# A change to a kernel

A Trainium2 kernel in raw Bass. Each change is traced through the code before it is run; then its result is given, and at the end why.

## The inputs

From the reference program:

~~~python
D_MODEL = 1024
BATCH = 1
SEQ = 512
DEPTH = 2
HEAD_DIM = 64
D_MIX = D_MODEL
DN_HEADS = 6
DN_WIDTH = DN_HEADS * HEAD_DIM
FX_HEADS = 6
FX_WIDTH = FX_HEADS * HEAD_DIM
POOL_GROUPS = 4
POOL_WIDTH = D_MIX - DN_WIDTH - FX_WIDTH
POOL_GROUP_DIM = POOL_WIDTH // POOL_GROUPS
POOL_WINDOWS = (2, 4, 8, 16)
CONV_WIDTH = 4
DN_CHUNK = 64
FX_BLOCK = 128
D_FF = 2816
N_EXPERTS = 8
TOP_K = 2
D_FF_EXPERT = 1536
N_DENSE = (DEPTH + 1) // 2
N_MOE = DEPTH // 2
EPS = 1e-6
N_IN = 4 * DN_WIDTH + 2 * DN_HEADS + 3 * FX_WIDTH + FX_HEADS + POOL_WIDTH
F32 = jnp.float32
DEPTH_2 = 1
CHUNK = 64
N_MEM = 256
A_HEADS = 8
A_HEAD_DIM = 64
A_WIDTH = A_HEADS * A_HEAD_DIM
DECAY_LORA = 64
AAA_LORA = 64
GATE_LORA = 128
LNX_EPS = 64e-5
B_BLOCKS = 8
B_WIDTH = 512
B_BLOCK_DIM = B_WIDTH // B_BLOCKS
B_CONV = 4
LRU_C = 8.0
X_HEADS = 4
X_HEAD_DIM = D_MODEL // X_HEADS
FFN_CONV = 3
NORM_EPS = 1e-6
RWKV_COLS = 3 * A_WIDTH + DECAY_LORA + AAA_LORA + GATE_LORA
_drawn_inputs = setup_inputs
def setup_inputs(seed=0):
    out = dict(first_inputs(seed))
    for name, value in second_inputs(seed + 1).items():
        if name != "x":
            out[name + "_2"] = value
    return out
def setup_inputs(seed=0):
    import zlib
    import numpy as np
    out = dict(_drawn_inputs(seed))
    spreads = {}
    factors = {'fx_qnorm': 3.849,
     'fx_knorm': 3.444,
     'b_in_2': 2.725,
     'k_k_2': 8.0,
     'k_a_2': 3.254,
     'lnx_g_2': 4.09,
     'lnx_b_2': 8.0,
     'conv_b_b_2': 3.892,
     'b_rg_a_2': 8.0,
     'b_rg_x_2': 8.0,
     'norm_x_g_2': 8.0,
     'norm_mem_g_2': 7.849,
     'ffn_conv_b_2': 33.618,
     'norm_ffn_g_2': 8.0}
    for name, (base, spread) in spreads.items():
        noise = np.random.default_rng([zlib.crc32(name.encode()), seed]).standard_normal(out[name].shape)
        drawn = base * np.exp(spread * noise) if base else spread * noise
        out[name] = __import__('jax').numpy.asarray(drawn.astype(out[name].dtype))
    for name, factor in factors.items():
        out[name] = (out[name] * factor).astype(out[name].dtype)
    return out
~~~

## The kernel

This version passes the check below. Parts that the changes do not touch are left out, as marked.

~~~python
import math
from contextlib import ExitStack
import concourse.bass as bass
from concourse import mybir
F32 = mybir.dt.float32
F32R = mybir.dt.float32r
ALU = mybir.AluOpType
ACT = mybir.ActivationFunctionType
AX = mybir.AxisListType
P = 128
T = 512
D = 1024
DT = D // P
TT = T // P
HD = 64
CH = 64
NCH = T // CH
EPS = 1e-6
BANK = 512
# ... lines 20 to 24 left out
        self.columns = {}
# ... lines 26 to 31 left out
    for _ in range(n):
        pe.transpose(out, m.ident[:, :], m.ident[:, :])
class Phase(ExitStack):
# ... lines 35 to 37 left out
    def sb(self, name, shape, dt=F32):
        self.tensors += 1
        return self.enter_context(self.nc.sbuf_tensor(f"{self.what}_{self.tensors}_{name}", shape, dt))
    def banks(self, n=8):
        return self.enter_context(self.nc.psum_tensor(f"{self.what}_psum", [P, n, BANK], F32))
    def sem(self, name):
        s = self.m.free_sems.pop() if self.m.free_sems else self.nc.alloc_semaphore(f"{name}_{self.what}_{len(self.sems)}")
        self.sems.append(s)
        return s
# ... lines 47 to 58 left out
        self.start, self.first_tap, self.taps, self.squares, self.sums = start, first_tap, taps, squares, sums
# ... lines 60 to 63 left out
    rows, i = [], m.ins
# ... lines 65 to 91 left out
    rows = row_params(m)
    total = sum(len(names) * n for names, _, n, _, _ in rows)
    stages = -(-total // P)
    m.early = Early(m, EARLY_AT)
# ... lines 96 to 110 left out
        ps = ph.banks()
# ... lines 112 to 114 left out
        block = ph.enter_context(nc.Block())
        places, at = [], 0
# ... lines 117 to 127 left out
        def _(pool):
            pool.memset(stage[:, :, :], 0.0).then_inc(zeroed, 1)
            pool.memset(m.ident[:, :], 0.0).then_inc(const, 1)
            pool.memset(m.ones[:, :], 1.0).then_inc(const, 1)
            pool.memset(m.eps[:, :], EPS).then_inc(const, 1)
            pool.memset(m.pair_ones[:, :], 0.0).then_inc(const, 1)
            pool.wait_ge(const, 4)
            pool.memset(m.pair_ones[0:HD, 0:HD], 1.0).then_inc(const, 1)
            pool.memset(m.pair_ones[HD:P, HD:P], 1.0).then_inc(const, 1)
            pool.wait_ge(const, 6)
            pool.affine_select(out=m.ident[:, :], in_=m.ident[:, :], compare_op=ALU.not_equal, fill=1.0, base=0,
                               pattern=[[-1, P]], channel_multiplier=1).then_inc(const, 1)
            make_early_masks(m, pool, masked)
        @block.sync
        def _(sp):
            for t in range(TT):
                sp.dma_start(xs[:, t, :], m.ins["x"][0, t * P:(t + 1) * P, :]).then_inc(x_landed[t], 16)
            sp.wait_ge(zeroed, 1)
            for s, r, k, o, width, src in places[0::2]:
                sp.dma_start(stage[r:r + k, s, o:o + width], src).then_inc(filled, 16)
            m.early.load(sp, gate_sources(m, 0, slice(0, HALF)))
        jobs = [(m.xT[:, k, :], k, T) for k in range(DT)] + [(m.params[:, s * P:(s + 1) * P], s, P) for s in range(stages)]
        @block.tensor
        def _(pe):
            pe.wait_ge(const, 7)
            for t in range(TT):
                pe.wait_ge(x_landed[t], 16)
                for k in range(DT):
                    last = pe.transpose(ps[:, k, t * P:(t + 1) * P], xs[:, t, k * P:(k + 1) * P], m.ident[:, :])
                    if t == TT - 1:
                        last.then_inc(turned, 1)
            pe.wait_ge(filled, 16 * len(places))
            for s in range(stages):
                pe.wait_ge(copied_odd if s % 2 else copied_even, s // 2 + 1)
                pe.transpose(ps[:, s, 0:P], stage[:, s, :], m.ident[:, :]).then_inc(turned, 1)
        @block.vector
        def _(dve):
            for n in range(0, len(jobs), 2):
                dst, bank, w = jobs[n]
                dve.wait_ge(turned, n + 1)
                dve.tensor_copy(dst, ps[:, bank, 0:w]).then_inc(copied_even, 1)
        @block.scalar
        def _(act):
            act.wait_ge(zeroed, 1)
            for s, r, k, o, width, src in places[1::2]:
                act.dma_start(stage[r:r + k, s, o:o + width], src).then_inc(filled, 16)
            for n in range(1, len(jobs), 2):
                dst, bank, w = jobs[n]
                act.wait_ge(turned, n + 1)
                act.activation(dst, ps[:, bank, 0:w], ACT.Copy).then_inc(copied_odd, 1)
# ... lines 178 to 181 left out
    def __init__(self, m, ph, ps, x, gain, hi, lo, n=T, full=None, rstd=None, keep=None):
# ... lines 183 to 252 left out
        self.tiles, self.hi, self.lo = tiles, hi, lo
# ... lines 254 to 317 left out
class Early:
    def __init__(self, m, at):
        self.tile = m.nc.alloc_sbuf_tensor_at("early", [P, EARLY], F32, offset=at)
        self.landed, self.sent = m.nc.alloc_semaphore("early_landed"), 0
    def load(self, sp, sources):
        kt, width, at = sources[0].shape[1], sum(src.shape[2] for src in sources), 0
        for src in sources:
            sp.dma_start(self.view(kt, width)[:, :, at:at + src.shape[2]], src).then_inc(self.landed, 16)
            at += src.shape[2]
            self.sent += 16
# ... lines 328 to 330 left out
    def __init__(self, groups, nf, load, hi, lo, dve, act=None, kt=DT, n=T, loads=(1, 1), after=None, tiles_a_group=1):
        self.groups, self.nf, self.load, self.hi, self.lo = groups, nf, load, hi, lo
        self.dve, self.act, self.kt, self.n, self.loads = dve, act, kt, n, loads
        self.after, self.tiles_a_group = after, tiles_a_group
        self.taken, self.base, self.begin, self.needs, self.by_rows = None, None, None, None, False
        self.heads = halves_of(nf)[0]
# ... lines 337 to 343 left out
        tiles = self.half(q)
        return buffer[:, self.kt * P * tiles.start:self.kt * P * tiles.stop].rearrange("p (k n) -> p k n", k=self.kt)
def over_groups(eng, groups, body, peel=False, middle=None):
    pairs = groups // 2
# ... lines 348 to 361 left out
def dense_phase(m, make_jobs, what="dense", first=None, then=None, slot_size=SLOT):
    nc = m.nc
    with Phase(m, what) as ph:
# ... lines 365 to 367 left out
        ps = ph.banks()
        landed = [[ph.sem(f"landed{s}{q}") for q in range(2)] for s in range(2)]
        first = first and first(ph, ps[:, 7:8])
        rounded, split, full, taken = (ph.sem(s) for s in ("rounded", "split", "full", "taken"))
# ... lines 372 to 377 left out
        block = ph.enter_context(nc.Block())
        group0, land0 = [], []
        g = 0
        at = [[0, 0], [0, 0]]
# ... lines 382 to 432 left out
            def _(pool):
                first.add_up(pool)
                if aside:
                    aside.gpsimd(pool)
# ... lines 437 to 482 left out
        def _(act):
            def round_unit(j, i, k, halves=(0, 1)):
                slot, unit, land = place(j, i, k)
                act.wait_ge(full, unit + 1)
                for q in halves:
                    if q == 0 and is_early(j, i, k):
                        act.wait_ge(m.early.landed, early_landed)
# ... lines 490 to 495 left out
            def round_part(act, n):
                if n == 0:
                    act.wait_ge(m.early.landed, early_landed)
# ... lines 499 to 528 left out
        def _(pe):
# ... lines 530 to 575 left out
            for j, job in enumerate(jobs):
                def body(i, k, j=j, job=job):
# ... lines 578 to 599 left out
                    for tiles, f in [(tiles, f) for tiles in passes for f in range(job.nf)]:
# ... lines 601 to 625 left out
                        for t in tiles:
# ... lines 627 to 633 left out
                            cols = slice(at * P, (at + 1) * P)
# ... lines 635 to 649 left out
def swiglu_jobs(m, ph, ps, buffers, norm, gate, up, down, ft, first):
    hid_hi, hid_lo, s, h = buffers
    scaled, silu_done, h_done, h_rounded = (ph.sem(n) for n in ("scaled", "silu_done", "h_done", "h_rounded"))
    def load(g):
        return [k_major(gate)[:, :, bass.ds(g * P, P)], k_major(up)[:, :, bass.ds(g * P, P)]]
# ... lines 655 to 681 left out
    half = 11
# ... lines 683 to 691 left out
    m.before = persist.sb("before", [P, CH])
# ... lines 693 to 719 left out
        for half in halves:
# ... lines 721 to 723 left out
    for half in halves:
# ... lines 725 to 731 left out
        for half in halves:
# ... lines 733 to 739 left out
def chunk_phase(m, r):
    nc = m.nc
    H, pairs = r.heads, r.heads // 2
    L = 6
    with Phase(m, "chunk") as ph:
# ... lines 745 to 747 left out
        ps = ph.banks()
# ... lines 749 to 755 left out
        block = ph.enter_context(nc.Block())
        rows = lambda k: slice(k * HD, (k + 1) * HD)
        chunk = lambda t, half: slice(t * P + half * CH, t * P + (half + 1) * CH)
        cols = lambda p, k: slice(p * P + k * HD, p * P + (k + 1) * HD)
# ... lines 760 to 774 left out
        def _(pool):
            for l in range(L):
                for p in range(pairs):
                    if l == 0:
                        pool.wait_ge(formed, n_forms * p + 1)
                    else:
                        pool.wait_ge(p1_full, step_of(l - 1, p))
                    if l == 1:
                        pool.wait_ge(xt_new, p + 1)
                        pool.wait_ge(nt_swapped, p + 1)
                    pool.tensor_tensor(nb[:, p], nt[:, p], eight(m.level[:, l, :]), ALU.mult).then_inc(masked, 1)
        @block.tensor
        def _(pe):
# ... lines 788 to 800 left out
            def from_v(p):
# ... lines 802 to 805 left out
                for k, half, t in by_half:
                    last = pe.matmul(place(2, k, half, t), r.v_tok[rows(half), t, cols(p, k)], qk[rows(half), p, k, t, :],
                                     start=True, stop=True)
                last.then_inc(y_full, 1)
                for k, half, t in by_chunk:
                    last = pe.matmul(place(1, half, k, t), ak[rows(half), p, k, t, :], r.v_tok[rows(half), t, cols(p, k)],
# ... lines 812 to 871 left out
            for p in range(pairs):
# ... lines 873 to 875 left out
                for k, half, t in by_half:
                    last = pe.matmul(place(p % 2, k, half, t), r.a_tok[rows(half), t, cols(p, k)], xt[rows(half), p, k, t, :],
# ... lines 878 to 889 left out
        def _(act):
# ... lines 891 to 905 left out
            for p in range(pairs):
                act.wait_ge(w_full, p + 1)
                act.activation(by_feature(r.w_t, p), slot(p % 2), ACT.Copy).then_inc(w_kept, 1)
        @block.vector
        def _(dve):
# ... lines 911 to 916 left out
            for p in range(pairs):
                for s, done, dst, mask in ((0, raw_n, nt, m.before), (1, raw_a, ak, m.before), (2, raw_q, r.qb, m.upto),
# ... lines 919 to 924 left out
            for l in range(1, L):
                for p in range(pairs):
                    if l < L - 1:
                        dve.wait_ge(x_full, from_1(l, p))
                        dve.wait_ge(x_new, step_of(l - 1, p))
                        dve.tensor_tensor(x[:, p], x[:, p], slot(2), ALU.add).then_inc(x_new, 1)
                    dve.wait_ge(xt_full, from_1(l, p))
                    dve.wait_ge(xt_new, step_of(l - 1, p))
                    dve.tensor_tensor(xt[:, p], xt[:, p], slot(3), ALU.add).then_inc(xt_new, 1)
            for p in range(pairs):
# ... lines 935 to 988 stand in the diff
                if c == NCH - 1:
                    break
                dve.wait_ge(s_new, c + 1)
                dve.tensor_tensor(held[:, :, :], r.states[:, c], r.last[:, :, c:c + 1].to_broadcast([P, pairs, HD]),
                                  ALU.mult).then_inc(s_dec, 1)
# ... lines 994 to 1044 stand in the diff
    turned, kept = ph.sem("turned"), ph.sem("kept")
    def tensor(pe):
        for k, (src, _, tile) in enumerate(tiles):
            if k >= banks:
                pe.wait_ge(kept, k - banks + 1)
            for t in range(nt):
                last = pe.transpose(ps[:, k % banks, t * P:(t + 1) * P], src[:, tile, t * P:(t + 1) * P], m.ident[:, :])
            last.then_inc(turned, 1)
    def vector(dve):
        for k, (_, dst, tile) in enumerate(tiles):
            dve.wait_ge(turned, k + 1)
            dve.tensor_copy(dst[:, :, tile * P:(tile + 1) * P],
                            ps[:, k % banks, 0:n].rearrange("p (t n) -> p t n", t=nt)).then_inc(kept, 1)
    return Part(tensor=tensor, vector=vector)
def turn_phase(m, pairs, n=T):
    with Phase(m, "turn") as ph:
        turn = turn_part(m, ph, ph.banks(), pairs, n)
        block = ph.enter_context(m.nc.Block())
        @block.tensor
        def _(pe):
            turn.tensor(pe)
        @block.vector
        def _(dve):
            turn.vector(dve)
def plain_job(m, w, first, groups, nf, dst, hi=None, lo=None, **more):
    def load(g):
        return two_loads(k_major(w), g * (nf * P) + first, nf)
# ... lines 1072 to 1077 left out
    return Job(groups, nf, load, hi if hi is not None else m.act_hi, lo if lo is not None else m.act_lo, dve, n=more.get("n", T))
def add_job(m, w, ps, nf=2):
    def load(g):
        return two_loads(k_major(w), g * (nf * P), nf)
# ... lines 1082 to 1084 left out
    return Job(DT // nf, nf, load, m.act_hi, m.act_lo, dve)
# ... lines 1086 to 1090 left out
def woven_phase(m, what, make_groups, first, make_aside):
    nc = m.nc
    with Phase(m, what) as ph:
        raw = [m.early.view(HALF, COLS)] + [ph.sb(f"raw{s}", [P, HALF, COLS]) for s in range(1, 3)]
        w_hi = [ph.sb(f"w_hi{s}", [P, HALF, COLS], F32R) for s in range(2)]
        w_lo = [ph.sb(f"w_lo{s}", [P, HALF, COLS], F32R) for s in range(2)]
        ps = ph.banks()
# ... lines 1098 to 1100 left out
        rounded, split, full, taken = (ph.sem(s) for s in ("rounded", "split", "full", "taken"))
        part_rounded, part_split = ph.sem("part_rounded"), ph.sem("part_split")
        parts = [slice(0, P), slice(P, COLS)]
        groups = make_groups(ph, ps, norm)
        aside = make_aside(ph, ps, taken)
        block = ph.enter_context(nc.Block())
        halves = [(g, k) for g in range(len(groups)) for k in range(2)]
        N = len(halves)
        bank = lambda g: 4 * (g % 2)
        early_landed = m.early.sent
        landed_by, total = [], [0, 0, 0]
        for h, (g, _) in enumerate(halves):
# ... lines 1113 to 1115 left out
        def _(sp):
            aside.sync(sp)
            for h, (g, k) in enumerate(halves):
                if h == 0:
                    continue
                if h >= 3:
                    sp.wait_ge(split, h - 2)
                at = 0
                for src in groups[g].sources:
                    width = src.shape[2]
                    sp.dma_start(raw[h % 3][:, :, at:at + width], src[:, k * HALF:(k + 1) * HALF, :]).then_inc(landed[h % 3], 16)
                    at += width
                assert at == COLS
        @block.gpsimd
        def _(pool):
            norm.add_up(pool)
            aside.gpsimd(pool)
        @block.scalar
        def _(act):
# ... lines 1135 to 1140 left out
            def round_part(act, n):
                if n == 0:
                    act.wait_ge(m.early.landed, early_landed)
# ... lines 1144 to 1253 left out
        ph.sem(n) for n in ("tap", "conv", "silu", "squared", "summed", "logged", "rooted", "normed"))
    (fsquared, fsummed, flogged, frooted, fnormed) = (
        ph.sem(n) for n in ("fsquared", "fsummed", "flogged", "frooted", "fnormed"))
    g_act, g_dve, rows_done, spread, made, turned, kept = (
        ph.sem(n) for n in ("g_act", "g_dve", "rows_done", "spread", "made", "turned", "kept"))
# ... lines 1259 to 1313 left out
    def keep(act, n, dst, p, bank=7):
# ... lines 1315 to 1441 left out
        for rows, total in ((slice(0, HD), into), (slice(HD, P), src)):
# ... lines 1443 to 1515 left out
    def turn(pe, src, p, bank=7):
# ... lines 1517 to 1586 left out
def forget_attention_part(m, ph, ps, r, fx, masked):
    H, PIECES = 6, 6 * TT
# ... lines 1589 to 1592 left out
        ph.sem(s) for s in ("v_turned", "v_kept", "even_copied", "even_own", "odd_own", "odd_keys"))
    scored, causal, topped, exped, inverse, normed, turned, kept, out_full, out_kept = (
        ph.sem(s) for s in ("scored", "causal", "topped", "exped", "inverse", "normed", "turned", "kept", "out_full", "out_kept"))
# ... lines 1596 to 1648 left out
        rows = slice((h % 2) * HD, (h % 2 + 1) * HD)
# ... lines 1650 to 1724 left out
    part.exped, part.kept, part.out_kept, part.PIECES, part.HEADS = exped, kept, out_kept, PIECES, H
    return part
def dn_core_phase(m, layer, r, fx, ready, then):
    nc = m.nc
    pairs, L = 3, 6
    with Phase(m, "core") as ph:
# ... lines 1731 to 1734 left out
        ps = ph.banks()
# ... lines 1736 to 1742 left out
        u_full, u_new, s_full, s_dec, s_new = (ph.sem(s) for s in ("u_full", "u_new", "s_full", "s_dec", "s_new"))
        begun, y_full, y_kept = (ph.sem(s) for s in ("begun", "y_full", "y_kept"))
# ... lines 1745 to 1747 left out
        block = ph.enter_context(nc.Block())
        rows = lambda k: slice(k * HD, (k + 1) * HD)
        chunk = lambda t, half: slice(t * P + half * CH, t * P + (half + 1) * CH)
        cols = lambda p, k: slice(p * P + k * HD, p * P + (k + 1) * HD)
# ... lines 1752 to 1789 left out
        def _(pe):
# ... lines 1791 to 1882 left out
            for c in range(NCH):
# ... lines 1884 to 1886 left out
                if c:
                    pe.wait_ge(s_new, c + 1)
# ... lines 1889 to 1892 left out
                    last.then_inc(u_full, 1)
# ... lines 1894 to 1896 left out
                pe.wait_ge(u_new, c + 1)
# ... lines 1898 to 1903 left out
                last.then_inc(s_full, 1)
                attention.tensor(pe, SCAN + 2 * c + 1)
            def within(p):
                b = 2 * (p % 2)
                if p >= 2:
                    pe.wait_ge(y_kept, p - 1)
                for t in range(TT):
                    for k in range(2):
                        for half in range(2):
                            last = pe.matmul(at_two(b, k, half, t), r.u_tok[rows(half), t, cols(p, k)], r.qb[rows(half), p, k, t, :],
                                             start=t == 0, stop=False, skip_group_check=True)
                last.then_inc(begun, 1)
            def across(p):
                b = 2 * (p % 2)
                pe.wait_ge(begun, p + 1)
                for c in range(1, NCH):
                    for k in range(2):
                        last = pe.matmul(at_two(b, k, c % 2, c // 2), r.states[rows(k), c, p, :], r.r_t[rows(k), p, c * CH:(c + 1) * CH],
                                         start=False, stop=c >= NCH - 2, skip_group_check=True)
                last.then_inc(y_full, 1)
            pe.wait_ge(u_new, NCH)
# ... lines 1925 to 1941 left out
        def _(sp):
            m.early.load(sp, then)
        @block.scalar
        def _(act):
# ... lines 1946 to 1962 left out
            for p in range(pairs):
                act.wait_ge(w_full, p + 1)
                act.activation(r.w_t[:, p, :].rearrange("p (t h n) -> p h t n", t=TT, h=2), two(0), ACT.Copy).then_inc(w_kept, 1)
# ... lines 1966 to 1982 left out
        def _(dve):
            for k in range(2):
                dve.tensor_scalar(own(0, k), r.rhs_rows[0:HD, :], r.row_of_head[0:HD, k:k + 1], None, ALU.mult).then_inc(own_0, 1)
            dve.memset(r.states[:, 0], 0.0).then_inc(s_new, 1)
# ... lines 1987 to 2000 left out
            for p in range(pairs):
# ... lines 2002 to 2005 left out
                dve.tensor_tensor(r.qb[:, p], two(2), dec[:, p], ALU.mult).then_inc(formed, 1)
# ... lines 2007 to 2026 left out
            for c in range(NCH):
                t, o = c // 2, (c % 2) * CH
                if c:
                    dve.wait_ge(u_full, c)
                    dve.tensor_tensor(pair_view(r.u_tok[o:o + CH, t, :]),
                                      ps[o:o + CH, 0:2, 0:pairs * HD].rearrange("p k (a d) -> p k a d", d=HD),
                                      pair_view(r.tz_tok[o:o + CH, t, :]), ALU.add).then_inc(u_new, 1)
                else:
                    dve.wait_ge(tz_kept, pairs)
                    dve.wait_ge(w_full, pairs)
                    dve.tensor_copy(r.u_tok[o:o + CH, t, :], r.tz_tok[o:o + CH, t, :]).then_inc(u_new, 1)
                if c == NCH - 1:
                    break
                dve.wait_ge(s_new, c + 1)
                dve.tensor_tensor(held[:, :, :], r.states[:, c], r.last[:, :, c:c + 1].to_broadcast([P, pairs, HD]),
                                  ALU.mult).then_inc(s_dec, 1)
                attention.vector(dve, SCAN + 2 * c)
                dve.wait_ge(s_dec, c + 1)
                dve.wait_ge(s_full, c + 1)
                dve.tensor_tensor(r.states[:, c + 1], held[:, :, :],
                                  ps[:, 2 + c % 2, 0:pairs * HD].rearrange("p (a d) -> p a d", d=HD), ALU.add).then_inc(s_new, 1)
# ... lines 2048 to 2058 left out
def gate_sources(m, l, rows=slice(0, DT)):
    return [k_major(m.ins["w_in"][l])[:, rows, c:c + n] for c, n in ((2700, 32), (1536, 32), (1542, 32), (2674, 288))]
def first_tile(w, tile=0):
    return [k_major(w)[:, :, tile * P:(tile + 1) * P]]
def mixer(m, l, then, route=None):
# ... lines 2064 to 2072 left out
        r.heads, r.decayed = 6, True
# ... lines 2074 to 2086 left out
            r.last = s.sb("last", [P, 3, NCH])
# ... lines 2088 to 2107 left out
            r.qb = s.sb("qb", [P, 3, 2, TT, CH])
            r.states = s.sb("states", [P, NCH, 3, HD])
# ... lines 2110 to 2175 left out
def route_phase(m, route, x_tok, x_rows, place, lists, table, slots, spare, piece):
# ... lines 2177 to 2179 left out
    with Phase(m, "route") as ph:
# ... lines 2181 to 2195 left out
        tiles, more, begin, end = (ph.sb(n, [P, 1]) for n in ("tiles", "more", "begin", "end"))
        mine, shift, before = (ph.sb(n, [P, N]) for n in ("mine", "shift", "before"))
        RUN, PROB, NTH, ONE = (slice(32 * q, 32 * q + E) for q in range(4))
        DEEP = 3 * 32 + E
        ps = ph.banks()
        (consts, filled, parts, summed, root, full, by_expert_done, logits_full, centred, exped, turned, kept, stored) = (
            ph.sem(n) for n in ("consts", "filled", "parts", "summed", "root", "full", "by_expert_done", "logits_full", "centred", "exped",
                                "turned", "kept", "stored"))
        v_done, t_full, prob_kept, nth_full, ended, made = (
            ph.sem(n) for n in ("v_done", "t_full", "prob_kept", "nth_full", "ended", "made"))
        block = ph.enter_context(nc.Block())
# ... lines 2207 to 2215 left out
        def _(pool):
            pool.iota(ints[:, :], [[1, P]], base=1, channel_multiplier=0).then_inc(consts, 1)
            pool.iota(more_ints[:, :, :], [[0, 4], [1, QUAD]], base=P + 1, channel_multiplier=0).then_inc(consts, 1)
            pool.iota(rows_i[:, :], [[1, N]], base=0, channel_multiplier=0).then_inc(consts, 1)
            pool.iota(first_i[:, :], [[0, 1]], base=0, channel_multiplier=1).then_inc(consts, 1)
            pool.iota(own_i[:, :, :], [[P, TT], [0, N]], base=0, channel_multiplier=1).then_inc(consts, 1)
            pool.memset(lower[:, :, :, :], 1.0).then_inc(filled, 1)
            pool.memset(tall[:, :], 0.0).then_inc(filled, 1)
            pool.memset(wide[:, :, :], 0.0).then_inc(filled, 1)
            pool.wait_ge(filled, 3)
            pool.memset(tall[ONE, :], 1.0).then_inc(filled, 1)
            pool.wait_ge(filled, 4)
            pool.affine_select(out=lower[:, :, :, :], in_=lower[:, :, :, :], compare_op=ALU.is_ge, fill=0.0, base=-1,
                               pattern=[[0, TT], [1, E], [-1, E]], channel_multiplier=0).then_inc(filled, 1)
        @block.sync
        def _(sp):
            for t in range(TT):
                sp.wait_ge(kept, 2 * t + 2)
                sp.dma_start(x_rows[t * P:(t + 1) * P, :], x_tok[:, t, :]).then_inc(stored, 16)
            sp.wait_ge(stored, 16 * TT)
        @block.scalar
        def _(act):
            act.wait_ge(m.early.landed, w_landed)
# ... lines 2239 to 2296 left out
            pe.wait_ge(v_done, STEPS["tiles"])
# ... lines 2298 to 2369 left out
            assert n == STEPS["tiles"]
# ... lines 2371 to 2391 left out
def experts_phase(m, x_rows, y_rows, place, lists, table, slots, spare, piece, then):
# ... lines 2393 to 2400 left out
        for half in group:
# ... lines 2402 to 2413 left out
    with Phase(m, "experts") as ph:
# ... lines 2415 to 2431 left out
        ps = ph.banks()
# ... lines 2433 to 2442 left out
        block = ph.enter_context(nc.Block())
# ... lines 2444 to 2451 left out
        def _(sp):
            def load(i, v, e):
# ... lines 2454 to 2567 left out
        def _(dve):
# ... lines 2569 to 2645 left out
            for n in range(2 * TT):
                t = n % TT
                cols = slice(t * P, (t + 1) * P)
# ... lines 2649 to 2654 left out
        def _(pe):
# ... lines 2656 to 2679 left out
            with pe.Fori(0, items(pe)) as i:
# ... lines 2681 to 2704 left out
                for v in range(U):
# ... lines 2706 to 2721 left out
                    for k in range(kt):
                        if k % (kt // 2) == 0:
                            pe.wait_ge(split, i * (2 * U) + (2 * v + k // (kt // 2) + 5))
                        cols = slice(k * BANK, (k + 1) * BANK)
# ... lines 2726 to 2770 left out
class SideTiles:
    def __init__(self, m, gain, rstd, weights, rows, at):
        place = lambda name, shape, offset: m.nc.alloc_sbuf_tensor_at(m.name(name), shape, F32, offset=offset)
        self.m, self.gain, self.rstd, self.weights, self.rows = m, gain, rstd, weights, rows
# ... lines 2775 to 2780 left out
        self.weighted, self.full, self.kept, self.scaled = (
            m.nc.alloc_semaphore(n) for n in ("side_weighted", "side_full", "side_kept", "side_scaled"))
    def load(self, sp, n):
        if n >= 2:
            sp.wait_ge(self.full, n - 1)
        sp.dma_start(self.w[n % 2][:, :, :], self.weights(n)).then_inc(self.landed[n % 2], 16)
# ... lines 2787 to 2792 left out
    def tensor(self, pe, ps, n, steps=range(DT)):
# ... lines 2794 to 2817 left out
    gelu, out, landed, conv, lam_a, lam_v, full, sig, v_done, a_done = (
        ph.sem(s) for s in ("gelu", "out", "landed", "conv", "lam_a", "lam_v", "full", "sig", "v_done", "a_done"))
# ... lines 2820 to 2823 left out
    bank = lambda n: n % 6
# ... lines 2825 to 2922 left out
        tiles = parts[n]
# ... lines 2924 to 2943 left out
        ps = ph.banks()
# ... lines 2945 to 2947 left out
        block = ph.enter_context(m.nc.Block())
        @block.sync
        def _(sp):
            rg.sync(sp)
            side.load(sp, 0)
            side.load(sp, 1)
            for n in range(6):
                side.load(sp, n + 2)
                side.store(sp, n)
            side.store(sp, 6)
        @block.gpsimd
        def _(pool):
            side.weigh(pool)
            for n in range(7):
                side.scale(pool, n)
# ... lines 2963 to 2979 left out
        def _(act):
            up.scalar(act)
            rg.scalar(act, lambda act, n: side.keep(act, ps, n), keys)
            side.keep(act, ps, 5)
            side.keep(act, ps, 6)
        @block.vector
        def _(dve):
            rg.start(dve)
            up.vector(dve)
            keys.squares(dve, up.steps)
            keys.lengths(dve)
            rg.scaled(dve)
            keys.products(dve)
            rg.vector(dve)
            keys.bonus(dve)
class LoraWeights:
# ... lines 2996 to 3000 left out
    def load(self, sp):
        i = self.m.ins
        sp.dma_start(self.wa[0:HD, :], i["w_lora_up_2"][0]).then_inc(self.landed, 16)
        sp.dma_start(self.wa[HD:P, :], i["a_lora_up_2"][0]).then_inc(self.landed, 16)
        sp.dma_start(self.wg[:, :], i["g_lora_up_2"][0]).then_inc(self.landed, 16)
def lora_part(m, ph, ps, rw, ld, a, g, lora):
    wa, wg = lora.wa, lora.wg
    full, kept, scaled = (ph.sem(s) for s in ("lora_full", "lora_kept", "lora_scaled"))
    def tensor(pe):
        pe.wait_ge(lora.landed, 48)
        for n in range(12):
            q, j = n // 4, n % 4
            cols = slice(j * P, (j + 1) * P)
# ... lines 3014 to 3034 left out
        self.m, self.r, self.k, self.a, self.kk, self.b, self.rows = m, rw[:, 0:4], rw[:, 4:8], a, kk, b, bonus_rows
        self.one_less = ph.sb("one_less", [P, 4])
        self.sums = ps[:, self.BANK0:self.BANK0 + 4, :]
# ... lines 3038 to 3097 left out
    scanned, before, a_done, v_done = (ph.sem(s) for s in ("scanned", "before", "a_done", "v_done"))
# ... lines 3099 to 3132 left out
        ps = ph.banks()
        scale = rw_scale_part(m, ph, rw, ld, kk, b, bd, kd, r.last)
        turned, kept = ph.sem("turned"), ph.sem("kept")
        block = ph.enter_context(m.nc.Block())
        tiles = [(v, r.v_tok, j, 0) for j in range(N)] + [(kk, r.a_tok, j, 3) for j in range(N)]
# ... lines 3138 to 3140 left out
        def _(sp):
            side.store(sp, 7)
            for q in range(2):
                sp.wait_ge(side.stored[q], 4 * 16)
        @block.gpsimd
        def _(pool):
            side.scale(pool, 7)
        @block.tensor
        def _(pe):
            for n, (src, _, j, steps) in enumerate(tiles):
                if n == N:
                    side.tensor(pe, ps, 7)
                if steps:
                    pe.wait_ge(scale.steps, steps)
                if n >= 6:
                    pe.wait_ge(kept, n - 5)
                for t in range(TT):
                    last = pe.transpose(ps[:, n % 6, t * P:(t + 1) * P], src[:, j, t * P:(t + 1) * P], m.ident[:, :])
                last.then_inc(turned, 1)
        @block.scalar
        def _(act):
            scale.scalar(act)
            side.keep(act, ps, 7)
            for n, (_, dst, j, _) in enumerate(tiles):
                act.wait_ge(turned, n + 1)
                act.activation(dst[:, :, j * P:(j + 1) * P], ps[:, n % 6, :].rearrange("p (t n) -> p t n", t=TT),
                               ACT.Copy).then_inc(kept, 1)
        @block.vector
        def _(dve):
            scale.vector(dve)
# ... lines 3171 to 3179 left out
    bank = lambda j: ps[:, ASIDE_BANKS[j], :]
# ... lines 3181 to 3267 left out
    part.load_memory, part.lo_done, part.tiles = load_memory, lo_done, N
    return part
def bias_job(m, ph, ps, norm, w, first, groups, nf, dst, name, bias0):
    biased = ph.sem("biased")
    def load(g):
        return two_loads(k_major(w), g * (nf * P) + first, nf)
# ... lines 3274 to 3282 left out
    job = Job(groups, nf, load, m.act_hi, m.act_lo, dve, act)
# ... lines 3284 to 3286 left out
def second_mixer(m):
    i = m.ins
    w = i["w_in_2"][0]
    RW = 14
    m.gate_rows = m.nc.dram_tensor("gate_rows", [P, DT, T], F32).ap()
    with Phase(m, "rstd") as top:
        rstd = top.sb("mix_rstd", [P, T])
        with Phase(m, "mix2") as s:
            rw = s.sb("rw", [P, RW, T])
# ... lines 3296 to 3304 left out
def recurrent_part(m, rw, bonus, g, rstd):
    i = m.ins
    w = i["w_in_2"][0]
    RW = 14
    gate_rows = m.gate_rows
    if True:
        with Phase(m, "recur") as s:
            side = SideTiles(m, "norm_mix_g", rstd, lambda n: k_major(w)[:, :, (RW + 8 + n) * P:(RW + 9 + n) * P], gate_rows, SIDE_AT)
            lora = LoraWeights(m, LORA_AT)
            r = Rule()
            r.heads, r.decayed = 8, False
# ... lines 3316 to 3318 left out
            ld_at = start + 32 * NCH + TT * 4 * P * 4 * 4
# ... lines 3320 to 3324 left out
            with Phase(m, "pxy") as s2:
                px, py = s2.sb("px", [P, 4, T]), s2.sb("py", [P, 4, T])
                def jobs(ph, ps, norm):
                    rows = bias_job(m, ph, ps, norm, w, 0, 7, 2, rw, "b_in", 0)
                    x, y = (bias_job(m, ph, ps, norm, w, (RW + 4 * q) * P, 2, 2, p, "b_in", RW + 4 * q) for q, p in enumerate((px, py)))
                    x.begin = lora.load
# ... lines 3331 to 3333 left out
            r.last = s.sb("last", [P, 4, NCH])
            r.a_tok, r.v_tok, r.bd_tok, r.kd_tok = (s.sb(n, [P, TT, 4 * P]) for n in ("a_tok", "v_tok", "bd_tok", "kd_tok"))
            with Phase(m, "ld") as s3:
                assert m.nc.sbuf_base <= ld_at
                s3.sb("room", [P, (ld_at - m.nc.sbuf_base) // 4 + 2 * 4 * T])
                with Phase(m, "bdkd") as s4:
                    kd = s4.sb("kd", [P, 4, T])
                    rw_scale_and_turn_phase(m, rw, ld, kk, b, a, kd, rw[:, 8:12], r, side)
            with Phase(m, "qb") as s5:
                r.qb = s5.sb("qb", [P, 4, 2, TT, CH])
                r.k_t, r.a_t, r.b_t, r.q_t, r.r_t = rw[:, 4:8], kk, b, rw[:, 0:4], rw[:, 0:4]
# ... lines 3345 to 3352 stand in the diff
    RW = 14
    gate_rows = m.gate_rows
    if True:
        with Phase(m, "merge") as s:
            h_hi, h_lo = s.sb("h_hi", [P, DT, T], F32R), s.sb("h_lo", [P, DT, T], F32R)
            ga, gb = rw[:, 0:8], s.sb("gb", [P, DT, T])
            mem_rows = rw[:, 8:12].rearrange("p (t a) n -> p t (a n)", a=2)
            scratch = gb[:, 0:2].rearrange("p a n -> p (a n)")
            def jobs(ph, ps, norm):
                aside = rw_out_part(m, ph, ps, rw[:, 4:8], rw[:, 8:12], bonus, g, rw[:, 0:4], m.act_hi[:, 0:4], m.act_lo[:, 0:4],
                                    mem_rows, mem_hi, mem_lo, scratch)
                sig, merged, m_hi, times = ph.sem("sig"), ph.sem("merged"), ph.sem("m_hi"), ph.sem("times")
                ga_landed, sig_a = ph.sem("ga_landed"), ph.sem("sig_a")
                def gate_job(dst, tile0):
                    def load(g):
                        return two_loads(k_major(w), g * (2 * P) + tile0 * P, 2)
# ... lines 3369 to 3377 left out
                    job = Job(4, 2, load, h_hi, h_lo, dve, act)
                    return job
                def branch_job(w_branch, first, second):
                    def load(g):
                        return two_loads(k_major(w_branch), g * (2 * P), 2)
# ... lines 3383 to 3399 left out
                    def act_first(eng, g, b, n):
                        eng.wait_ge(ga_landed, 16)
                        for f in range(2):
                            c = g * 2 + (m.columns["b_in"] + RW + 8 + f)
# ... lines 3404 to 3409 left out
                    x = slice(first, first + 4)
                    job = Job(4, 2, load, m.act_hi[:, x], m.act_lo[:, x], dve, act if second else act_first, kt=4)
# ... lines 3412 to 3416 left out
                return [gate_job(gb, RW + 16), branch_job(i["w_branch_a_2"][0], 0, False),
                        branch_job(i["w_branch_b_2"][0], 4, True), out], aside
            dense_phase(m, jobs, "merge", norm_of(m, "norm_mix_g", h_hi, h_lo, rstd=rstd), first_tile(i["w_cq_2"][0]), 2 * DT * P)
def cross_attention_phase(m, q, k, v_tok, o_t, then):
    nc = m.nc
    H, M = 4, 256
    with Phase(m, "cross") as ph:
        prob, prob_t = ph.sb("prob", [P, 2, TT, M]), ph.sb("prob_t", [P, 2, 2, T])
        top, total = ph.sb("top", [P, 2, TT]), ph.sb("total", [P, 2, TT])
        ps = ph.banks()
        scored, topped, exped, inverse, normed, turned, kept, out_full, out_kept = (
            ph.sem(s) for s in ("scored", "topped", "exped", "inverse", "normed", "turned", "kept", "out_full", "out_kept"))
        block = ph.enter_context(nc.Block())
        score = lambda h, i: ps[:, 2 * (h % 2) + i // 2, (i % 2) * M:(i % 2 + 1) * M]
        @block.sync
        def _(sp):
            m.early.load(sp, then)
        @block.tensor
        def _(pe):
# ... lines 3436 to 3461 left out
            for h in range(H):
                turn(h)
                if h + 2 < H:
# ... lines 3465 to 3467 left out
        def _(dve):
# ... lines 3469 to 3491 left out
            for h in range(H):
                if h + 2 < H:
                    tops(h + 2)
                outs(h)
                if h + 2 < H:
                    norms(h + 2)
        @block.scalar
        def _(act):
# ... lines 3500 to 3515 left out
            for h in range(H):
                keep(h)
                if h + 2 < H:
                    exps(h + 2)
def rows_job(m, w, first, x_hi, x_lo, dst, ps):
    NF = 2
    def load(g):
        return [k_major(w)[:, half * DT // 2:(half + 1) * DT // 2, bass.ds(g * (NF * P) + first, NF * P)] for half in range(2)]
    def dve(eng, g, b, n):
        return eng.tensor_copy(dst[:, :, bass.ds(g * (NF * P), NF * P)], ps[:, b:b + 2, 0:NF * P])
    job = Job(D // (NF * P), NF, load, x_hi, x_lo, dve)
    job.by_rows, job.heads = True, DT // 2
    return job
def cross_mixer(m, q, k, mem_hi, mem_lo):
    i = m.ins
    M = 256
    with Phase(m, "cr") as s:
# ... lines 3533 to 3544 left out
        cross_attention_phase(m, q, k, v_tok, o, first_tile(i["w_co_2"][0]))
        dense_phase(m, lambda ph, ps, norm: [add_job(m, i["w_co_2"][0], ps)], "w_co",
                    lambda ph, ps: Split(ph, [o[:, t, :] for t in range(DT)], m.act_hi, m.act_lo), first_tile(i["w_ffn_in_2"][0]))
# ... lines 3548 to 3604 left out
def final_phase(m, x, last):
    nc = m.nc
    sq, h = last.sq, last.h
    with Phase(m, "final") as ph:
# ... lines 3609 to 3615 left out
        cols = lambda half: slice(half * BANK, (half + 1) * BANK)
        LATE = range(last.EARLY, DT)
        @block.scalar
        def _(act):
            for k in LATE:
                act.activation(sq[:, k, :], x[:, k, :], ACT.Square).then_inc(squared, 1)
            act.wait_ge(summed, 1)
            act.activation(root_tok[:, :], ps[:, 7, 0:TT], ACT.Ln, scale=1.0 / D, bias=m.eps[:, 0:1]).then_inc(root, 1)
            act.wait_ge(root, 1)
            act.activation(root_tok[:, :], root_tok[:, :], ACT.Exp, scale=-0.5).then_inc(root, 1)
            act.wait_ge(root, 2)
            for n in range(0, 2 * TT, 2):
                half, t = pieces[n]
                act.wait_ge(turned, n + 1)
                act.activation(rows[:, t, cols(half)], ps[:, n, :], ACT.Copy, scale=root_tok[:, t:t + 1]).then_inc(copied_even, 1)
# ... lines 3631 to 3651 left out
        def _(dve):
            dve.wait_ge(last.added, last.EARLY - 1)
            dve.wait_ge(squared, 1)
            dve.tensor_tensor(sq[:, 0, :], sq[:, 0, :], sq[:, last.EARLY, :], ALU.add).then_inc(added, 1)
            dve.wait_ge(squared, 2)
            dve.wait_ge(added, 1)
            dve.tensor_tensor(sq[:, 0, :], sq[:, 0, :], sq[:, last.EARLY + 1, :], ALU.add).then_inc(added, 1)
            for k in LATE:
                dve.tensor_scalar(h[:, k, :], x[:, k, :], col(m, last.gain, k), None, ALU.mult).then_inc(weighted, 1)
            dve.wait_ge(root, 2)
            for n in range(1, 2 * TT, 2):
                half, t = pieces[n]
                dve.wait_ge(turned, n + 1)
                dve.tensor_scalar(rows[:, t, cols(half)], ps[:, n, :], root_tok[:, t:t + 1], None, ALU.mult).then_inc(copied_odd, 1)
        @block.sync
        def _(sp):
            for n, (half, t) in enumerate(pieces):
                sp.wait_ge(copied_odd if n % 2 else copied_even, n // 2 + 1)
                sp.dma_start(m.out[0, t * P:(t + 1) * P, cols(half)], rows[:, t, cols(half)]).then_inc(stored, 16)
            sp.wait_ge(stored, 16 * len(pieces))
# ... lines 3672 to 3696 left out
~~~

## The check

Each version is built for the chip and then run in the instruction-level simulator with its race detector on. The run must end, and the outputs must be finite and agree with the reference within bounds. A version can fail by a data race, a semaphore race, a deadlock, NaN or inf, wrong values, a read of memory that it has not written, or a refusal by the build. The simulator fills memory that was never written with NaN and refuses most reads of bytes that still belong to an earlier tile.

## Change 1, to the kernel above

~~~diff
--- before.py
+++ after.py
@@ -935,54 +935,72 @@
                 dve.wait_ge(tz_full, p + 1)
                 dve.tensor_copy(r.tz_tok[:, :, p * P:(p + 1) * P].rearrange("p t (k d) -> p k t d", k=2),
                                 slot(2 + p % 2)).then_inc(tz_kept, 1)
-def scan_phase(m, r):
+def scan_and_read_phase(m, r, then):
     nc = m.nc
-    H, pairs = r.heads, r.heads // 2
+    pairs = r.heads // 2
     with Phase(m, "scan") as ph:
         ps = ph.banks()
-        u_full, u_new, s_full, s_dec, s_new = (ph.sem(s) for s in ("u_full", "u_new", "s_full", "s_dec", "s_new"))
+        u_full, u_new, s_full, s_dec, s_new, full, kept = (
+            ph.sem(s) for s in ("u_full", "u_new", "s_full", "s_dec", "s_new", "full", "kept"))
         held = ph.sb("held", [P, pairs, HD])
         block = ph.enter_context(nc.Block())
+        rows = lambda k: slice(k * HD, (k + 1) * HD)
+        def read_place(p, k, c):
+            at = (c % 2) * TT * CH + (c // 2) * CH
+            return ps[rows(k), 4 + p, at:at + CH]
+        @block.sync
+        def _(sp):
+            m.early.load(sp, then)
         @block.tensor
         def _(pe):
+            def across(c, p, k):
+                pe.matmul(read_place(p, k, c), r.states[rows(k), c, p, :], r.r_t[rows(k), p, c * CH:(c + 1) * CH], start=False,
+                          stop=False, skip_group_check=True)
+            def within(c, p, k):
+                t, o = c // 2, (c % 2) * CH
+                return pe.matmul(read_place(p, k, c), r.u_tok[o:o + CH, t, p * P + k * HD:p * P + (k + 1) * HD],
+                                 r.qb[o:o + CH, p, k, t, :], start=c == 0, stop=c == NCH - 1, skip_group_check=True)
             for c in range(NCH):
                 t, o = c // 2, (c % 2) * CH
-                b = 4 * (c % 2)
                 if c:
                     pe.wait_ge(s_new, c + 1)
                     for k in range(2):
                         for p in range(pairs):
-                            rows = slice(k * HD, (k + 1) * HD)
-                            last = pe.matmul(ps[o:o + CH, b + k, p * HD:(p + 1) * HD], r.w_t[rows, p, c * CH:(c + 1) * CH],
-                                             r.states[rows, c, p, :], start=True, stop=True)
+                            last = pe.matmul(ps[o:o + CH, k, p * HD:(p + 1) * HD], r.w_t[rows(k), p, c * CH:(c + 1) * CH],
+                                             r.states[rows(k), c, p, :], start=True, stop=True)
                     last.then_inc(u_full, 1)
-                if c == NCH - 1:
-                    break
-                if not r.decayed:
+                    for p in range(pairs):
+                        for k in range(2):
+                            across(c, p, k)
+                if c < NCH - 1:
                     for k in range(2):
                         for p in range(pairs):
                             cols = slice(p * P + k * HD, p * P + (k + 1) * HD)
-                            pe.matmul(ps[k * HD:(k + 1) * HD, b + 2, p * HD:(p + 1) * HD], r.kd_tok[o:o + CH, t, cols],
+                            pe.matmul(ps[rows(k), 2 + c % 2, p * HD:(p + 1) * HD], r.kd_tok[o:o + CH, t, cols],
                                       r.v_tok[o:o + CH, t, cols], start=p == 0, stop=False, skip_group_check=True)
                 pe.wait_ge(u_new, c + 1)
-                for k in range(2):
-                    for p in range(pairs):
-                        cols = slice(p * P + k * HD, p * P + (k + 1) * HD)
-                        last = pe.matmul(ps[k * HD:(k + 1) * HD, b + 2, p * HD:(p + 1) * HD], r.bd_tok[o:o + CH, t, cols],
-                                         r.u_tok[o:o + CH, t, cols], start=r.decayed and p == 0, stop=p == pairs - 1,
-                                         skip_group_check=True)
-                last.then_inc(s_full, 1)
+                if c < NCH - 1:
+                    for k in range(2):
+                        for p in range(pairs):
+                            cols = slice(p * P + k * HD, p * P + (k + 1) * HD)
+                            last = pe.matmul(ps[rows(k), 2 + c % 2, p * HD:(p + 1) * HD], r.bd_tok[o:o + CH, t, cols],
+                                             r.u_tok[o:o + CH, t, cols], start=False, stop=p == pairs - 1, skip_group_check=True)
+                    last.then_inc(s_full, 1)
+                for p in range(pairs):
+                    for k in range(2):
+                        last = within(c, p, k)
+                    if c == NCH - 1:
+                        last.then_inc(full, 1)
         @block.vector
         def _(dve):
             dve.memset(r.states[:, 0], 0.0).then_inc(s_new, 1)
             for c in range(NCH):
                 t, o = c // 2, (c % 2) * CH
-                b = 4 * (c % 2)
                 pair_view = lambda ap: ap.rearrange("p (a k d) -> p k a d", k=2, d=HD)
                 if c:
                     dve.wait_ge(u_full, c)
                     dve.tensor_tensor(pair_view(r.u_tok[o:o + CH, t, :]),
-                                      ps[o:o + CH, b:b + 2, 0:pairs * HD].rearrange("p k (a d) -> p k a d", d=HD),
+                                      ps[o:o + CH, 0:2, 0:pairs * HD].rearrange("p k (a d) -> p k a d", d=HD),
                                       pair_view(r.tz_tok[o:o + CH, t, :]), ALU.add).then_inc(u_new, 1)
                 else:
                     dve.tensor_copy(r.u_tok[o:o + CH, t, :], r.tz_tok[o:o + CH, t, :]).then_inc(u_new, 1)
@@ -994,51 +1012,12 @@
                 dve.wait_ge(s_dec, c + 1)
                 dve.wait_ge(s_full, c + 1)
                 dve.tensor_tensor(r.states[:, c + 1], held[:, :, :],
-                                  ps[:, b + 2, 0:pairs * HD].rearrange("p (a d) -> p a d", d=HD), ALU.add).then_inc(s_new, 1)
-def read_phase(m, r, then):
-    nc = m.nc
-    pairs = r.heads // 2
-    with Phase(m, "read") as ph:
-        ps = ph.banks()
-        begun, full, kept = ph.sem("begun"), ph.sem("full"), ph.sem("kept")
-        block = ph.enter_context(nc.Block())
-        rows = lambda k: slice(k * HD, (k + 1) * HD)
-        @block.sync
-        def _(sp):
-            m.early.load(sp, then)
-        @block.tensor
-        def _(pe):
-            def within(p):
-                for t in range(TT):
-                    for k in range(2):
-                        for half in range(2):
-                            last = pe.matmul(ps[rows(k), 2 * p + half, t * CH:(t + 1) * CH],
-                                             r.u_tok[rows(half), t, p * P + k * HD:p * P + (k + 1) * HD], r.qb[rows(half), p, k, t, :],
-                                             start=t == 0, stop=False, skip_group_check=True)
-                last.then_inc(begun, 1)
-            def across(p):
-                pe.wait_ge(begun, p + 1)
-                for c in range(1, NCH):
-                    for k in range(2):
-                        last = pe.matmul(ps[rows(k), 2 * p + c % 2, (c // 2) * CH:(c // 2 + 1) * CH], r.states[rows(k), c, p, :],
-                                         r.r_t[rows(k), p, c * CH:(c + 1) * CH], start=False, stop=c >= NCH - 2,
-                                         skip_group_check=True)
-                last.then_inc(full, 1)
-            within(0)
-            for p in range(pairs):
-                if p + 1 < pairs:
-                    within(p + 1)
-                across(p)
-        @block.vector
-        def _(dve):
+                                  ps[:, 2 + c % 2, 0:pairs * HD].rearrange("p (a d) -> p a d", d=HD), ALU.add).then_inc(s_new, 1)
             for p in range(pairs):
                 dve.wait_ge(full, p + 1)
                 y = r.y_t[:, p, :].rearrange("p (t h n) -> p h t n", t=TT, h=2)
-                new = ps[:, 2 * p:2 * p + 2, 0:TT * CH].rearrange("p h (t n) -> p h t n", t=TT)
-                if r.decayed:
-                    dve.tensor_copy(y, new).then_inc(kept, 1)
-                else:
-                    dve.tensor_tensor(y, y, new, ALU.add).then_inc(kept, 1)
+                new = ps[:, 4 + p, :].rearrange("p (h t n) -> p h t n", h=2, t=TT)
+                dve.tensor_tensor(y, y, new, ALU.add).then_inc(kept, 1)
 def turn_part(m, ph, ps, pairs, n=T, banks=8):
     nt = n // P
     tiles = [(src, dst, tile) for src, dst, k in pairs for tile in range(k)]
@@ -3345,8 +3324,7 @@
                 r.w_t, r.y_t, r.tz_tok, r.u_tok = kk, rw[:, 4:8], r.a_tok, r.a_tok
                 chunk_phase(m, r)
                 r.states = s5.sb("states", [P, NCH, 4, HD])
-                scan_phase(m, r)
-                read_phase(m, r, first_tile(w, RW + 16))
+                scan_and_read_phase(m, r, first_tile(w, RW + 16))
 def merge_part(m, rw, bonus, g, rstd, mem_hi, mem_lo):
     i = m.ins
     w = i["w_in_2"][0]
~~~

### Trace

1. Hunks in order.
 - `scan_phase` becomes `scan_and_read_phase(m, r, then)`, with semaphores `full` and `kept` added; `H` is dropped, and `rows` and `read_place` (banks 4..7) are added.
 - A sync block now calls `m.early.load(sp, then)`.
 - PE: the u product moves from banks `b + k` to `k`, and the state product from `b + 2` to `2 + c % 2`. `across` and `within` now run inside the chunk loop, and the last trip is guarded instead of broken out of.
 - DVE: the u read uses `0:2`, the state read uses `2 + c % 2`, and the y addition moves to the end.
 - `read_phase` goes away, with its `begun` semaphore and the block boundary before it.
 - The call site makes one call in place of two.

2. Names. `b` was used in the PE products and the two DVE reads. All are rewritten, and the printed lines between the hunks (`held`, `r.states[:, c]`, `r.last`) hold no `b`. `H` has no remaining use in the function. The `r.decayed` branches are gone, and the caller printed sets `r.heads, r.decayed = 8, False`, so pairs = 4 and both the kd term and `y + new` are the right arms. Whether left-out lines still call the old names is not visible; the dn mixer has its own `dn_core_phase`.

3. Bank budget. u takes banks 0 and 1, state takes 2 and 3, and y takes 4 + p for p = 0..3, so 4..7. Eight banks, none shared. Columns of y: c = 0 at 0, c = 1 at 256, c = 2 at 64, c = 6 at 192, c = 7 at 256 + 192 = 448, ending at 512. That fills one bank exactly, without overlap.

4. Do the written bits survive in a y bank? At c = 0 there is no `across`; `within(0, p, k)` has `start=c == 0`, so it clears bank 4 + p over quadrants `rows(k)` and writes columns 0..63. k = 0 clears partitions 0..63 and k = 1 clears 64..127, so neither harms the other. At c = 1 `across` has `start=False` onto clear columns 256..319 and overwrites; `within(1)` finds the bits set and adds. Middle trip c = 4: `across` overwrites 128..191, `within` adds. Last, c = 7: the same at 448..511. No later `start=True` reaches banks 4..7. The Trainium skill's PSUM page states this clear-per-bank-and-quadrant rule, and the single start fits it. Chunk 0 lacks `across`, but `r.states[:, 0]` is zero, and the removed code also began at c = 1.

5. State bank bits. For kd, `start=p == 0` clears the bank for `rows(k)`; p = 1..3 overwrite clear columns, and bd with `start=False` adds to each. The old bd `start=r.decayed and p == 0` was False here too. Value unchanged.

6. Semaphores by hand. DVE memset: s_new 1; copy: u_new 1. PE c = 0: kd, wait u_new 1, bd, s_full 1, within. DVE: s_dec 1, waits s_full 1, s_new 2. PE c = 1 waits s_new 2, u_full 1; DVE waits u_full 1, u_new 2. At c = 4 PE waits s_new 5, given by the state add of trip 3. At c = 7 PE waits s_new 8 = 1 + 7 additions; u_full reaches 7, and DVE waits 7; u_new reaches 8. s_full ends at 7, the largest wait being 7. `full` is incremented once per p in trip 7, reaching 4; DVE waits 1..4. No cycle: DVE leaves by `break` at c = 7 and enters the y loop, while PE needs nothing further from it.

7. Is single buffering of the u banks safe? DVE at c reads `ps[o:o + CH, 0:2]`. PE writes banks 0 and 1 next at c + 1, after s_new ≥ c + 2. That increment follows s_full ≥ c + 1, which PE gives only after u_new ≥ c + 1, the completion of the read. While DVE reads u, PE can be in `across` (banks 4..7) or kd (bank 2 + c % 2). Disjoint banks.

8. State bank reuse. kd at c = 2 writes bank 2, last read by DVE at c = 0 with completion s_new 2; PE has passed s_new ≥ 3. At c = 1 kd uses bank 3, unread before. During DVE's read of bank 2 + c % 2, PE runs only `within` on 4..7, then stops at its s_new wait. That closes this pair.

9. Final y reads. `full` for p sits on `within(7, p, 1)`; the TensorE page has matmuls complete in program order, so all earlier writes to bank 4 + p are done. PE goes on to bank 5 + p while DVE reads 4 + p, so no shared bank. The view `(h t n)` puts h at stride 256 and t at 64, matching `(c % 2) * TT * CH + (c // 2) * CH`; y uses `(t h n)`, so chunk 2t + h lands at its own place.

10. Could TensorE writes from different row tiles overlap in one bank and quadrant? `across` reads rows k into partitions `rows(k)`; `within` reads rows o. For k unlike c % 2 these are different row tiles on one target. At c = 7 the order is across p = 0..3 and then, with no kd between, a wait on u_new 8. That value needs u_full 7, which PE gave before `across`, so it may already be met. Between across(7, p, k) and within(7, p, k) stand seven other matmuls, and those aimed at the same bank and quadrant are none. The nearest same-bank neighbours, across k = 0 and 1, use different quadrants, which are measured clean. Between within(c) and across(c + 1) stand the s_new wait and eight u products. The u products keep row tile k in bank k; the state banks keep row tile o because 2 + c % 2 follows the parity of o. The row-tile hazard is not met back to back, though spacing rather than a semaphore keeps the first pair apart.

11. Data hazards in SBUF. `u_tok` and `tz_tok` are both `a_tok`. DVE at c + 1 rewrites only chunk c + 1 in place, while `within(c)` reads chunk c after u_new ≥ c + 1. DVE writes states[c + 1] while `across` reads states[c]. `r_t` is `rw[:, 0:4]` and y is `rw[:, 4:8]`; the final addition touches only y. `qb` is not written here.

12. Does the earlier `early.load` hit anything live? It now runs beside `held`, [P, 4, 64] fp32, 1 KiB, allocated after `states`. EARLY_AT is in left-out lines, so no sum can be formed. The previous phase had the same load with `states` allocated, so only 1 KiB is new. Consumers wait on the counted `m.early.landed`. The last consumers lie in phases before this block.

13. Operand rules. `within`: both operands on partitions o..o + 63, stationary 64 columns, moving 64, output at partition 0 or 64. `across`: both on `rows(k)`. fp32 throughout. The DVE addition has one PSUM input. Legal.

14. Weighing: counts balance, banks are disjoint, and the written bits follow a single start per bank and quadrant. The riskiest new access is chunked accumulation in banks 4..7 with one start, closed by `start=c == 0` placed before any `across`. The unseen place is the 1 KiB of `held` against the early tile. The forecast is that the check is passed.

Verdict before the run: it passes the check (chance of passing: 89 in 100).

### Result

The version failed with a data race.

~~~text
PsumBankConflict: PSUM bank conflict (core 0): PE WRITE(scan_54_psum) and the earlier PE WRITE(scan_54_psum) both use PSUM bank 4, partitions 64-95, and nothing orders them: the earlier instruction is PE instruction #12827 and engine PE is only synchronized with PE instructions through #12825. PSUM collision: two Tensor Engine matmuls from different row tiles (stationary operands at SBUF partitions 0 and 64, tiling mode 64x64) write the same PSUM bank quadrant (partitions 64-127 and 64-127) without ordering. The PE array runs different row tiles of one tiling mode concurrently; on trn2 this is NRT error 1004 (PSUM_COLLISION) at 4 or more fp32 columns per matmul and silently wrong sums at 1-2 columns.
Prior Instruction I-16333 :  PE Matmult out=[dt.float32@scan_54_psum_set+264192:[[4096, 64], [1, 64]]] in=[dt.float32@qb_52_1_qb_set+256:[[2048, 64], [1, 64]], dt.float32@recur_30_3_a_tok_set+64:[[2048, 64], [1, 64]]] start_tensor_calc=True stop_tensor_calc=False tile_size=(64, 64) tile_position=(0, 64) 
Current Instruction I-16350 :  PE Matmult out=[dt.float32@scan_54_psum_set+264448:[[4096, 64], [1, 64]]] in=[dt.float32@mix2_27_1_rw_set+458816:[[7168, 64], [1, 64]], dt.float32@qb_52_2_states_set+131328:[[2048, 64], [1, 64]]] start_tensor_calc=False stop_tensor_calc=False tile_size=(64, 64) tile_position=(64, 64) 
~~~

## Trying a fix

The message sets `within(0, 0, 1)`, stationary `r.u_tok` at partition 0, against `across(1, 0, 1)`, stationary `r.states` at 64. Both write bank 4, partitions 64-127. The wait on `s_new` 2 reaches back only to the state product that gives `s_full`, which precedes `within`. Step 10 named these row tiles but trusted distance. Change 1 dropped `begun` and its wait, and called `across` and `within` in every chunk. The reverse pair is also open: `u_new` needs only `u_full`, given before `across`, and at c = 1 the k = 0 products go from row tile 0 to 64. A repair here needs a completion wait or an explicit drain at both changes, in every chunk. All eight banks are used, so a semaphore is the small cure; the u and state banks each keep one row tile.

~~~diff
--- before.py
+++ after.py
@@ -941,6 +941,6 @@
     with Phase(m, "scan") as ph:
         ps = ph.banks()
-        u_full, u_new, s_full, s_dec, s_new, full, kept = (
-            ph.sem(s) for s in ("u_full", "u_new", "s_full", "s_dec", "s_new", "full", "kept"))
+        u_full, u_new, s_full, s_dec, s_new, full, kept, y_turn = (
+            ph.sem(s) for s in ("u_full", "u_new", "s_full", "s_dec", "s_new", "full", "kept", "y_turn"))
         held = ph.sb("held", [P, pairs, HD])
         block = ph.enter_context(nc.Block())
@@ -955,6 +955,6 @@
         def _(pe):
             def across(c, p, k):
-                pe.matmul(read_place(p, k, c), r.states[rows(k), c, p, :], r.r_t[rows(k), p, c * CH:(c + 1) * CH], start=False,
-                          stop=False, skip_group_check=True)
+                return pe.matmul(read_place(p, k, c), r.states[rows(k), c, p, :], r.r_t[rows(k), p, c * CH:(c + 1) * CH],
+                                 start=False, stop=False, skip_group_check=True)
             def within(c, p, k):
                 t, o = c // 2, (c % 2) * CH
@@ -970,7 +970,9 @@
                                              r.states[rows(k), c, p, :], start=True, stop=True)
                     last.then_inc(u_full, 1)
+                    pe.wait_ge(y_turn, 2 * c - 1)
                     for p in range(pairs):
                         for k in range(2):
-                            across(c, p, k)
+                            last = across(c, p, k)
+                    last.then_inc(y_turn, 1)
                 if c < NCH - 1:
                     for k in range(2):
@@ -987,4 +989,6 @@
                                              r.u_tok[o:o + CH, t, cols], start=False, stop=p == pairs - 1, skip_group_check=True)
                     last.then_inc(s_full, 1)
+                if c:
+                    pe.wait_ge(y_turn, 2 * c)
                 for p in range(pairs):
                     for k in range(2):
@@ -992,4 +996,6 @@
                     if c == NCH - 1:
                         last.then_inc(full, 1)
+                if c < NCH - 1:
+                    last.then_inc(y_turn, 1)
         @block.vector
         def _(dve):
~~~

`within(0)` gives `y_turn` 1. In chunk c, `across` waits for 2c - 1 and gives 2c, and `within` waits for 2c and gives 2c + 1. At c = 7 the waits are 13 and 14; no later increment is needed. Each wait counts only earlier TensorE work, so it cannot form a cycle, and both row-tile changes are closed. One more semaphore is the new cost; a hidden fault in the final y read is the smaller risk. Chance of passing: 91 in 100.

The patched version passed the check.

The run confirms that the two waits on `y_turn` together clear the message; neither was tested alone, and the patched version was not run on a chip. The patch cures the fault and keeps the merged loop, giving up overlap between one whole batch and the next, even for `k` whose row tile stays the same. "in every chunk" is too wide: chunk 0 has no `across` and needs no wait.

## Why change 1 failed

The deciding rule, in the message and on the Trainium skill's PSUM page, is that two matmuls from different row tiles of one tiling mode may not write one bank and quadrant at once, and software must order them. Before the change, `begun` on the last `within(p)` and `pe.wait_ge(begun, p + 1)` before `across(p)` gave that order.

The page reports a real error 1004 for such writes at 4 or more fp32 columns when they overlap; the matmuls here write 64 columns. Whether the intervening matmuls would keep them apart on a chip was not run.

The trace in hindsight. Step 10 found the hazard and both pairs, then dismissed it: "The row-tile hazard is not met back to back, though spacing rather than a semaphore keeps the first pair apart." It assumed that intervening matmuls amount to an order. They do not: the TensorE page lets different row tiles run concurrently. The step's counts, seven matmuls in one gap and eight u products in the other, are right but decide nothing. Its remark that writes to different quadrants of one bank "are measured clean" also goes too far: the PSUM page measured that for two different engines, not for two row tiles of TensorE. The message here concerns a shared quadrant, and the patched version leaves the `across` writes for k = 0 and k = 1 unordered and passes.

The removed code showed the need. There each bank `2 * p + half` took `within` writes from one row tile only, and still `across` waited. Step 1 noted that `begun` went; no step listed what it protected. Step 14 then named the written bits as the risk, which `start=c == 0` does settle, and left the row tiles out.

Step 12 also asserts where the last early-tile consumers lie, which the printed lines do not show.

To carry over. When a change interleaves matmuls of one tiling mode whose operands start at different SBUF partitions into one PSUM bank and quadrant, name for each pair the semaphore raised after the earlier write and awaited before the later, or an explicit drain between them. Matmuls in between are not such an order, and a removed semaphore like `begun` must have its purpose accounted for.
